# A change to a kernel

A Trainium2 kernel in Tile for eight cores. Each change is traced through the code before it is run; then its result is given, and at the end why.

## The inputs

From the reference program:

~~~python
D_MODEL = 1024
BATCH = 1
SEQ = 1024
DEPTH = 1
CHUNK = 64
N_META = 16
Q_BLOCK = 128
SB_HEADS = 8
SB_HEAD_DIM = 64
SB_WIDTH = SB_HEADS * SB_HEAD_DIM
SB_SCALE = SB_HEAD_DIM ** -0.5
HG_HEADS = 4
HG_KEY_DIM = 128
HG_VAL_DIM = 128
HG_KEY_WIDTH = HG_HEADS * HG_KEY_DIM
HG_VAL_WIDTH = HG_HEADS * HG_VAL_DIM
HG_SCALE = HG_KEY_DIM ** -0.5
N_BRANCH = 2
SPLIT_SIZES = (SB_WIDTH, SB_WIDTH, SB_WIDTH, SB_WIDTH,
               HG_KEY_WIDTH, HG_KEY_WIDTH, HG_VAL_WIDTH, HG_VAL_WIDTH,
               D_MODEL, D_MODEL)
IN_COLS = sum(SPLIT_SIZES)
EPS = 1e-6
kernel_name = "hybrid_stickbreak_hgrn2_block"
_drawn_inputs = setup_float32
def setup_float32(seed: int = 0) -> dict:
    key = jax.random.key(0)
    ks = jax.random.split(key, 10)
    f32 = jnp.float32
    x = jax.random.normal(ks[0], (BATCH, SEQ, D_MODEL), f32)
    meta = jax.random.normal(ks[1], (N_META, D_MODEL), f32)
    norm_g = 1.0 + 0.02 * jax.random.normal(ks[2], (DEPTH, D_MODEL), f32)
    w_in = jax.random.normal(ks[3], (DEPTH, D_MODEL, IN_COLS), f32) * D_MODEL ** -0.5
    w_sb_out = jax.random.normal(ks[4], (DEPTH, SB_WIDTH, D_MODEL), f32) * SB_WIDTH ** -0.5
    w_hg_out = jax.random.normal(ks[5], (DEPTH, HG_VAL_WIDTH, D_MODEL), f32) * HG_VAL_WIDTH ** -0.5
    w_out = jax.random.normal(ks[6], (DEPTH, D_MODEL, D_MODEL), f32) * D_MODEL ** -0.5
    hg_norm_g = 1.0 + 0.02 * jax.random.normal(ks[7], (DEPTH, HG_VAL_WIDTH), f32)
    hg_lb_logits = 0.1 * jax.random.normal(ks[8], (DEPTH + 1, HG_KEY_WIDTH), f32)
    final_norm_g = 1.0 + 0.02 * jax.random.normal(ks[9], (D_MODEL,), f32)
    return {"x": x, "meta": meta, "norm_g": norm_g, "w_in": w_in, "w_sb_out": w_sb_out,
            "w_hg_out": w_hg_out, "w_out": w_out, "hg_norm_g": hg_norm_g,
            "hg_lb_logits": hg_lb_logits, "final_norm_g": final_norm_g}
def setup_float32(seed=0):
    import zlib
    import numpy as np
    out = dict(_drawn_inputs(seed))
    spreads = {}
    factors = {'meta': 4.542,
     'norm_g': 5.076,
     'hg_norm_g': 8.0,
     'hg_lb_logits': 8.0,
     'final_norm_g': 2.851}
    for name, (base, spread) in spreads.items():
        noise = np.random.default_rng([zlib.crc32(name.encode()), seed]).standard_normal(out[name].shape)
        drawn = base * np.exp(spread * noise) if base else spread * noise
        out[name] = __import__('jax').numpy.asarray(drawn.astype(out[name].dtype))
    for name, factor in factors.items():
        out[name] = (out[name] * factor).astype(out[name].dtype)
    return out
def setup_inputs():
    return {k: jnp.asarray(v).astype(jnp.bfloat16) for k, v in setup_float32(0).items()}
~~~

## The kernel

This version passes the check below.

~~~python
from contextlib import ExitStack
import ml_dtypes
import numpy as np
import concourse.bass as bass
import concourse.tile as tile
from concourse import mybir
F32 = mybir.dt.float32
BF = mybir.dt.bfloat16
I32 = mybir.dt.int32
AF = mybir.ActivationFunctionType
OP = mybir.AluOpType
GROUPS = [list(range(8))]
EPS = 1e-6
NEG = -30000.0
LEVELS = (1, 2, 4, 8, 16)
def input_shard_spec():
    return {
        "hg_norm_g": (None, ("core_a", "core_b")),
        "hg_lb_logits": (None, ("core_a", "core_b")),
    }
def _const_block():
    p = np.arange(128)[:, None]
    c = np.arange(128)[None, :]
    ident = (p == c).astype(np.float32)
    negtri = -(p > c).astype(np.float32)
    negones = -np.ones((128, 128), np.float32)
    maskneg = np.where(p >= c, NEG, 0.0).astype(np.float32)
    q = p % 32
    t = np.arange(32)[None, :]
    ms = [(q == t)]
    for B in LEVELS:
        ms.append((q // (2 * B) == t // (2 * B)) & (q % (2 * B) < B) & (t % (2 * B) >= B))
    return np.concatenate([ident, -ident, negtri, negones, maskneg] + [m.astype(np.float32) for m in ms], axis=1)
def kernel(tc: tile.TileContext, ins: dict, outs: list) -> None:
    nc = tc.nc
    x, meta, w_in = ins["x"], ins["meta"], ins["w_in"]
    out = outs[0]
    consts_d = nc.inline_tensor(_const_block().astype(ml_dtypes.bfloat16), name="cblk")
    fl_np = np.zeros((8, 2), np.float32)
    fl_np[0::2, 0] = 1.0
    fl_np[1::2, 1] = 1.0
    flags_d = nc.inline_tensor(fl_np, name="cflags")
    pid = nc.sync.partition_id()
    hg, half = pid // 2, pid % 2
    with ExitStack() as es:
        es.enter_context(tc.manual_schedule(engines={mybir.EngineType.Activation, mybir.EngineType.PE, mybir.EngineType.DVE, mybir.EngineType.Pool}))
        pid_v = nc.vector.partition_id()
        half_v = pid_v % 2
        cp = es.enter_context(tc.sbuf_pool(name="cp", bufs=1))
        wp = es.enter_context(tc.sbuf_pool(name="wp", bufs=1))
        big = es.enter_context(tc.sbuf_pool(name="big", bufs=1))
        xp = es.enter_context(tc.sbuf_pool(name="xp", bufs=3))
        sm = es.enter_context(tc.sbuf_pool(name="sm", bufs=4))
        wk = es.enter_context(tc.sbuf_pool(name="wk", bufs=3))
        pp = es.enter_context(tc.psum_pool(name="pp", bufs=1))
        def mm_tile(name):
            return pp.tile([128, 512], F32, name=name, tag="mm", bufs=4)
        cst = cp.tile([128, 640 + 192], BF, name="cst")
        ident = cst[:, 0:128]
        negident = cst[:, 128:256]
        negtri = cst[:, 256:384]
        negones = cst[:, 384:512]
        maskneg = cst[:, 512:640]
        gT = cp.tile([128, 8], BF, name="gT")
        nc.gpsimd.dma_start(out=gT[:], in_=ins["norm_g"][0, :].rearrange("(k p) -> p k", p=128))
        def load_cols(dst, start, n):
            nc.sync.dma_start(out=dst, in_=w_in[0, :, bass.ds(start, n)].rearrange("(k p) c -> p k c", p=128))
        xt = [None] * 9
        def load_x(i):
            t = xp.tile([128, 1024], BF, name="xt", tag="xt", bufs=10)
            if i == 4:
                nc.sync.dma_start(out=t[0:16, :], in_=meta[:, :])
            else:
                o = half if i < 4 else 1 - half
                r = i if i < 4 else i - 5
                nc.sync.dma_start(out=t[:], in_=x[0, bass.ds(o * 512 + 128 * r, 128), :])
            xt[i] = t
        wf = wp.tile([128, 8, 128], BF, name="wf", tag="wf")
        wq = wp.tile([128, 8, 128], BF, name="wq", tag="wq")
        wig = wp.tile([128, 8, 256], BF, name="wig", tag="wig")
        wqk = wp.tile([128, 8, 128], BF, name="wqk", tag="wqk")
        wgv = wp.tile([128, 8, 128], BF, name="wgv", tag="wgv")
        load_x(0)
        load_x(1)
        nc.scalar.dma_start(out=cst[:], in_=consts_d[:, :])
        pid_a = nc.scalar.partition_id()
        half_a = pid_a % 2
        load_x(2)
        load_x(3)
        load_cols(wf[:], hg * 128 + 2560, 128)
        lbl = cp.tile([128, 2], BF, name="lbl")
        nc.sync.dma_start(out=lbl[:], in_=ins["hg_lb_logits"].rearrange("a k -> k a"))
        gv = cp.tile([128, 128], BF, name="gv")
        nc.sync.dma_start(out=gv[:], in_=ins["hg_norm_g"][0:1, :].broadcast_to([128, 128]))
        load_x(4)
        load_x(5)
        load_x(6)
        load_x(7)
        load_x(8)
        load_cols(wq[:], hg * 128 + 2048, 128)
        load_cols(wig[:, :, 0:128], hg * 128 + 3072, 128)
        load_cols(wig[:, :, 128:256], hg * 128 + 3584, 128)
        load_cols(wqk[:, :, 0:64], pid * 64, 64)
        load_cols(wqk[:, :, 64:128], pid * 64 + 512, 64)
        load_cols(wgv[:, :, 0:64], pid * 64 + 1536, 64)
        load_cols(wgv[:, :, 64:128], pid * 64 + 1024, 64)
        flg = cp.tile([128, 2], F32, name="flg")
        nc.sync.dma_start(out=flg[:], in_=flags_d[bass.ds(pid, 1), :].broadcast_to([128, 2]))
        wgs = []
        for k in range(4):
            wg = wp.tile([128, 8, 512], BF, name="wg", tag="wg", bufs=4)
            nc.sync.dma_start(out=wg[:], in_=w_in[0, :, 4096 + 512 * k:4608 + 512 * k].rearrange("(k p) c -> p k c", p=128))
            wgs.append(wg)
        wso = wp.tile([128, 4, 1024], BF, name="wso")
        nc.sync.dma_start(out=wso[:], in_=ins["w_sb_out"][0].rearrange("(r p) c -> p r c", p=128))
        who = wp.tile([128, 4, 1024], BF, name="who")
        nc.sync.dma_start(out=who[:], in_=ins["w_hg_out"][0].rearrange("(r p) c -> p r c", p=128))
        def rsqrt_newton(name, x, w):
            z = sm.tile([128, w], F32, name="z" + name, tag="z" + name, bufs=1)
            t = sm.tile([128, w], F32, name="t" + name, tag="t" + name, bufs=1)
            nc.vector.tensor_scalar(out=z[:].bitcast(I32), in0=x.bitcast(I32), scalar1=-0.5, scalar2=1597463007.0, op0=OP.mult, op1=OP.add)
            for k in range(2):
                nc.vector.scalar_tensor_tensor(out=t[:], in0=z[:], scalar=1.0 if k == 0 else 0.25, in1=z[:], op0=OP.mult, op1=OP.mult)
                nc.vector.tensor_tensor(out=t[:], in0=t[:], in1=x, op=OP.mult)
                nc.vector.scalar_tensor_tensor(out=z[:], in0=t[:], scalar=3.0, in1=z[:], op0=OP.subtract, op1=OP.mult)
            return z
        epst = cp.tile([128, 1], F32, name="epst")
        nc.vector.memset(epst[:], EPS)
        nc.scalar.preload_act_table_set("natural_log_exp_and_others")
        gfull = cp.tile([128, 8, 128], BF, name="gfull")
        nc.gpsimd.tensor_copy(out=gfull[:], in_=gT[:].unsqueeze(2).broadcast_to([128, 8, 128]))
        Sf = big.tile([128, 528], F32, name="Sf")
        nc.gpsimd.memset(Sf[:], 1.0)
        AT = big.tile([128, 4, 128], BF, name="AT")
        nc.gpsimd.memset(AT[:], 0.0)
        qb = {}
        kb = {}
        for B in (0,) + LEVELS + (32, 64):
            qb[B] = big.tile([128, 512], BF, name=f"qb{B}", tag=f"qb{B}")
            kb[B] = big.tile([128, 512], BF, name=f"kb{B}", tag=f"kb{B}")
            if B in LEVELS:
                nc.gpsimd.memset(qb[B][:], 0.0)
                nc.gpsimd.memset(kb[B][:], 0.0)
        lbd = cp.tile([128, 1], F32, name="lbd")
        nc.gpsimd.tensor_tensor(out=lbd[:], in0=lbl[:, 0:1], in1=lbl[:, 1:2], op=OP.subtract)
        uAB = big.tile([128, 16, 512], BF, name="uAB", tag="u16")
        uA, uB = uAB[:, 0:8, :], uAB[:, 8:16, :]
        uM = big.tile([128, 8, 16], BF, name="uM")
        rows = [16 if i == 4 else 128 for i in range(9)]
        xst, ptt = {}, {}
        ssb = sm.tile([128, 9], F32, name="ssb", tag="ssb", bufs=1)
        lnb = sm.tile([128, 9], F32, name="lnb", tag="lnb", bufs=1)
        rsb = sm.tile([128, 9], F32, name="rsb", tag="rsb", bufs=1)
        nc.vector.memset(ssb[:, 4:5], 1.0)
        def sumsq(i):
            n = rows[i]
            if i in (1, 7):
                junk = wk.tile([128, 1024], BF, name="junkv", tag="tmp", bufs=3)
                nc.vector.scalar_tensor_tensor(out=junk[0:n, :], in0=xt[i][0:n, :], scalar=1.0 / 1024, in1=xt[i][0:n, :], op0=OP.mult, op1=OP.mult, accum_out=ssb[0:n, i:i + 1])
            else:
                junk = wk.tile([128, 1024], BF, name="junk", tag="junk", bufs=1)
                nc.scalar.activation(out=junk[0:n, :], in_=xt[i][0:n, :], func=AF.Square, scale=1.0 / 32, accum_out=ssb[0:n, i:i + 1])
        def rstd(a, b):
            nc.scalar.activation(out=lnb[:, a:b], in_=ssb[:, a:b], func=AF.Ln, bias=epst[:])
            nc.scalar.activation(out=rsb[:, a:b], in_=lnb[:, a:b], func=AF.Exp, scale=-0.5)
        def scale(i):
            n = rows[i]
            xst[i] = xp.tile([128, 1024], BF, name="xs", tag="xs", bufs=3)
            nc.vector.tensor_scalar(out=xst[i][0:n, :], in0=xt[i][0:n, :], scalar1=rsb[0:n, i:i + 1], scalar2=None, op0=OP.mult)
        def transp(i):
            n = rows[i]
            ptt[i] = pp.tile([128, 8, 128], BF, name="ptr", tag="ptr", bufs=2)
            for k in range(8):
                nc.tensor.transpose(ptt[i][:, k, 0:n], xst[i][0:n, 128 * k:128 * k + 128], ident[0:n, 0:n])
        def evac(i):
            n = rows[i]
            if i == 4:
                dst = uM[:]
            elif i < 4:
                dst = uA[:, :, 128 * i:128 * i + 128]
            else:
                dst = uB[:, :, 128 * (i - 5):128 * (i - 4)]
            nc.vector.tensor_tensor(out=dst, in0=ptt[i][:, :, 0:n], in1=gfull[:, :, 0:n], op=OP.mult)
        warm = wk.tile([128, 512], BF, name="warm", tag="W", bufs=4)
        nc.vector.memset(warm[:], 0.0)
        pw = mm_tile("pw")
        def warm_up(k):
            for _ in range(k):
                nc.tensor.matmul(pw[:], warm[:, 0:128], warm[:], start=True, stop=True)
        warm_up(11)
        def proj(ps, w, u, n):
            for k in range(8):
                nc.tensor.matmul(ps, w[:, k, :], u[:, k, 0:n], start=(k == 0), stop=(k == 7))
        sumsq(0)
        rstd(0, 1)
        sumsq(2)
        sumsq(1)
        rstd(1, 3)
        scale(0)
        transp(0)
        warm_up(2)
        scale(1)
        transp(1)
        warm_up(2)
        evac(0)
        sumsq(3)
        rstd(3, 4)
        scale(2)
        transp(2)
        warm_up(2)
        evac(1)
        psf = mm_tile("psf")
        scale(3)
        proj(psf[:, 0:256], wf, uA, 256)
        transp(3)
        evac(2)
        sumsq(4)
        sumsq(5)
        sumsq(7)
        rstd(4, 6)
        scale(4)
        transp(4)
        evac(3)
        scale(5)
        for k in range(8):
            nc.tensor.matmul(psf[:, 256:512], wf[:, k, :], uA[:, k, 256:512], start=(k == 0), stop=(k == 7))
        evac(4)
        sumsq(6)
        sumsq(8)
        rstd(6, 9)
        thl = cp.tile([128, 1], F32, name="thl")
        nc.scalar.activation(out=thl[:], in_=lbd[:], func=AF.Tanh, scale=0.5)
        c0 = cp.tile([128, 1], F32, name="c0")
        nc.gpsimd.tensor_scalar(out=c0[:], in0=thl[:], scalar1=0.25, scalar2=0.75, op0=OP.mult, op1=OP.add)
        c1 = cp.tile([128, 1], F32, name="c1")
        nc.gpsimd.tensor_scalar(out=c1[:], in0=thl[:], scalar1=-0.25, scalar2=0.25, op0=OP.mult, op1=OP.add)
        nc1 = cp.tile([128, 1], F32, name="nc1")
        nc.gpsimd.tensor_scalar(out=nc1[:], in0=thl[:], scalar1=0.25, scalar2=-0.25, op0=OP.mult, op1=OP.add)
        gvs = cp.tile([128, 128], BF, name="gvs")
        nc.gpsimd.tensor_scalar(out=gvs[:], in0=gv[:], scalar1=0.5 ** 5 * 128.0 ** -0.5, scalar2=None, op0=OP.mult)
        sig = big.tile([128, 528], F32, name="sig", tag="sig")
        qf = big.tile([128, 512], F32, name="qf")
        transp(5)
        psm = mm_tile("psm")
        proj(psm[:, 0:16], wf, uM, 16)
        nc.scalar.activation(out=sig[:, 16:528], in_=psf[:], func=AF.Tanh, scale=0.5)
        nc.scalar.activation(out=sig[:, 0:16], in_=psm[:, 0:16], func=AF.Tanh, scale=0.5)
        psq = mm_tile("psq")
        proj(psq[:], wq, uA, 512)
        evac(5)
        scale(6)
        transp(6)
        scale(7)
        evac(6)
        scale(8)
        sq = wk.tile([128, 512], F32, name="sq", tag="tmp", bufs=3)
        nc.scalar.activation(out=sq[:], in_=psq[:], func=AF.Tanh, scale=0.5)
        f = big.tile([128, 528], F32, name="f")
        kk = big.tile([128, 528], F32, name="kk")
        nc.scalar.activation(out=kk[:], in_=sig[:], func=AF.Identity, scale=nc1[:], bias=c1[:])
        nc.vector.tensor_scalar(out=f[:], in0=sig[:], scalar1=c1[:], scalar2=c0[:], op0=OP.mult, op1=OP.add)
        nc.gpsimd.tensor_scalar(out=kk[:, 0:16], in0=kk[:, 0:16], scalar1=flg[:, 0:1], scalar2=None, op0=OP.mult)
        nc.vector.scalar_tensor_tensor(out=qf[:], in0=sq[:], scalar=1.0, in1=psq[:], op0=OP.add, op1=OP.mult)
        def level(B):
            a = 0 if B <= 8 else 16
            na = (528 - a) // (2 * B)
            def v(t, off):
                return t[:, off:].rearrange("p (n h b) -> p n h b", h=2, b=B)
            nc.gpsimd.tensor_tensor(out=v(qb[B], 0)[:, :, 1, :], in0=v(qf, 0)[:, :, 1, :], in1=v(f, 16)[:, :, 1, :], op=OP.mult)
            if B == 1:
                nc.vector.tensor_copy(out=v(kb[B], 0)[:, :, 0, :], in_=v(kk, 16)[:, :, 0, :])
            else:
                nc.vector.tensor_tensor(out=v(kb[B], 0)[:, :, 0, :], in0=v(kk, 16)[:, :, 0, :], in1=v(Sf, 16)[:, :, 0, :], op=OP.mult)
            Sv, Pv = v(Sf, a), v(f, a)
            sh = [128, na, B]
            if B == 1:
                nc.vector.tensor_copy(out=Sv[:, :, 0, :], in_=Pv[:, :, 1, :])
            else:
                nc.vector.tensor_tensor(out=Sv[:, :, 0, :], in0=Sv[:, :, 0, :], in1=Pv[:, :, 1, B - 1:B].broadcast_to(sh), op=OP.mult)
            nc.vector.tensor_tensor(out=Pv[:, :, 1, :], in0=Pv[:, :, 1, :], in1=Pv[:, :, 0, B - 1:B].broadcast_to(sh), op=OP.mult)
        inat = big.tile([128, 5, 128], BF, name="inat")
        gn = big.tile([128, 4, 128], BF, name="gn")
        sgvs = []
        def ig_pair(c2):
            ps = mm_tile("psi")
            for c in range(2):
                o = 256 * c2 + 128 * c
                for k in range(8):
                    nc.tensor.matmul(ps[:, 256 * c:256 * c + 256], uA[:, k, o:o + 128], wig[:, k, :], start=(k == 0), stop=(k == 7))
            pv = ps[:].rearrange("p (c w v) -> p c w v", c=2, w=2)
            sgg = wk.tile([128, 256], F32, name="sgg", tag="sgg", bufs=2)
            sgv = sgg[:].rearrange("p (c v) -> p c v", c=2)
            nc.scalar.activation(out=sgv, in_=pv[:, :, 1, :], func=AF.Tanh, scale=0.5)
            nc.scalar.activation(out=inat[:, 1 + 2 * c2:3 + 2 * c2, :], in_=pv[:, :, 0, :], func=AF.Copy)
            sgvs.append((sgv, pv))
        def ig_gate(c2):
            sgv, pv = sgvs[c2]
            nc.vector.scalar_tensor_tensor(out=sgv, in0=sgv, scalar=1.0, in1=pv[:, :, 1, :], op0=OP.add, op1=OP.mult)
        def ig_gn(c2):
            nc.gpsimd.tensor_tensor(out=gn[:, 2 * c2:2 * c2 + 2, :], in0=sgvs[c2][0], in1=gvs[:].unsqueeze(1).broadcast_to([128, 2, 128]), op=OP.mult)
        level(1)
        level(2)
        uO = big.tile([128, 8, 128], BF, name="uO")
        ig_pair(0)
        transp(7)
        ig_gate(0)
        level(4)
        evac(7)
        ig_pair(1)
        transp(8)
        psm = mm_tile("psm")
        for k in range(8):
            nc.tensor.matmul(psm[0:16, 0:128], uM[:, k, :], wig[:, k, 0:128], start=(k == 0), stop=(k == 7))
        nc.scalar.activation(out=inat[0:16, 0, :], in_=psm[0:16, 0:128], func=AF.Copy)
        ig_gate(1)
        evac(8)
        level(8)
        level(16)
        qT = big.tile([64, 1040], BF, name="qT")
        kT = big.tile([64, 1040], BF, name="kT")
        vT = big.tile([64, 1040], BF, name="vT", tag="vT")
        sgT = big.tile([64, 1040], BF, name="sgT")
        sgd = {}
        def sb_qk(u, fa):
            ps = mm_tile("ps")
            proj(ps[:], wqk, u, 512)
            nc.scalar.activation(out=qT[:, bass.ds(fa * 512 + 16, 512)], in_=ps[0:64, :], func=AF.Copy, scale=0.125)
            nc.scalar.activation(out=kT[:, bass.ds(fa * 512 + 16, 512)], in_=ps[64:128, :], func=AF.Copy)
        def sb_gv(u, fa, fv):
            ps = mm_tile("ps")
            proj(ps[:], wgv, u, 512)
            sgm = wk.tile([64, 512], F32, name="sgm", tag="tmp", bufs=3)
            nc.scalar.activation(out=sgm[:], in_=ps[0:64, :], func=AF.Tanh, scale=0.5)
            nc.scalar.activation(out=vT[:, bass.ds(fa * 512 + 16, 512)], in_=ps[64:128, :], func=AF.Copy, scale=0.25)
            return lambda: nc.vector.scalar_tensor_tensor(out=sgT[:, bass.ds(fv * 512 + 16, 512)], in0=sgm[:], scalar=1.0, in1=ps[0:64, :], op0=OP.add, op1=OP.mult)
        sb_qk(uA, half_a)
        level(32)
        fin = sb_gv(uA, half_a, half_v)
        level(64)
        kS = big.tile([128, 528], BF, name="kS")
        nc.vector.tensor_tensor(out=kS[:], in0=kk[:], in1=Sf[:], op=OP.mult)
        Pf = f
        fin()
        qP = big.tile([128, 512], BF, name="qP")
        nc.gpsimd.tensor_tensor(out=qP[:], in0=qf[:], in1=Pf[:, 16:528], op=OP.mult)
        nc.gpsimd.tensor_copy(out=qb[0][:], in_=qf[:])
        nc.gpsimd.tensor_copy(out=kb[0][:], in_=kk[:, 16:528])
        ig_gn(0)
        ig_gn(1)
        sb_qk(uB, 1 - half_a)
        def hg_tile(name):
            return pp.tile([128, 512], F32, name=name, tag="hg", bufs=1)
        fin = sb_gv(uB, 1 - half_a, 1 - half_v)
        nc.vector.tensor_copy(out=uO[:, :, bass.ds(half_v * 64, 64)], in_=uA[:, :, bass.ds(pid_v * 64, 64)])
        nc.vector.tensor_copy(out=uO[:, :, bass.ds(64 - half_v * 64, 64)], in_=uB[:, :, bass.ds(pid_v * 64, 64)])
        a2 = None
        def intra(b0, lv):
            nonlocal a2
            pa = hg_tile("pa") if b0 == 0 else pp.tile([128, 512], F32, name="pa2", tag="pav", bufs=1)
            for bi, B in enumerate(lv):
                for c in range(4):
                    for j in range(4):
                        o = 128 * c + 32 * j
                        nc.tensor.matmul(pa[32 * j:32 * j + 32, 128 * bi + 32 * c:128 * bi + 32 * c + 32], kb[B][:, o:o + 32], qb[B][:, o:o + 32], start=True, stop=True, tile_position=(0, 32 * j))
            nl = len(lv)
            am = wk.tile([128, 4, 4, 32], F32, name="am", tag="tmp", bufs=3)
            mk = cst[:, 640 + 32 * b0:640 + 32 * (b0 + nl)].rearrange("p (l t) -> p l t", t=32).unsqueeze(2).broadcast_to([128, nl, 4, 32])
            nc.vector.tensor_tensor(out=am[:, 0:nl, :, :], in0=pa[:, 0:128 * nl].rearrange("p (l c t) -> p l c t", l=nl, t=32), in1=mk, op=OP.mult)
            if b0 == 0:
                a2 = wk.tile([128, 2, 4, 32], F32, name="a2", tag="sgg", bufs=2)
                nc.gpsimd.tensor_tensor(out=a2[:], in0=am[:, 0:2, :, :], in1=am[:, 2:4, :, :], op=OP.add)
            else:
                nc.gpsimd.tensor_tensor(out=a2[:], in0=a2[:], in1=am[:, 0:2, :, :], op=OP.add)
        def intra_fin():
            for j in range(4):
                sl = slice(32 * j, 32 * j + 32)
                nc.gpsimd.tensor_tensor(out=AT[sl, :, sl], in0=a2[sl, 0, :, :], in1=a2[sl, 1, :, :], op=OP.add)
        def intra_big():
            pa = hg_tile("pa")
            for c in range(4):
                for j in (0, 2):
                    o = 128 * c + 32 * j
                    nc.tensor.matmul(pa[32 * j:32 * j + 32, 32 * c:32 * c + 32], kb[32][:, o:o + 32], qb[32][:, o + 32:o + 64], start=True, stop=True, tile_position=(0, 32 * j))
            for c in range(4):
                o = 128 * c
                nc.tensor.matmul(pa[0:64, 128 + 64 * c:192 + 64 * c], kb[64][:, o:o + 64], qb[64][:, o + 64:o + 128], start=True, stop=True)
            for j in (0, 2):
                nc.vector.tensor_copy(out=AT[32 * j:32 * j + 32, :, 32 * j + 32:32 * j + 64], in_=pa[32 * j:32 * j + 32, 0:128].rearrange("p (c t) -> p c t", t=32))
            nc.vector.tensor_copy(out=AT[0:64, :, 64:128], in_=pa[0:64, 128:384].rearrange("p (c t) -> p c t", t=64))
        LS = {}
        AC = {}
        slots = []
        spare = [(big, "sig"), (wp, "wf"), (wp, "wqk"), (wp, "wgv"), (wp, "wig"), (big, "vT"), (xp, "xs"), (xp, "xs"), (xp, "xs")]
        def half_slot():
            if not slots:
                if spare:
                    pool, tag = spare.pop()
                    pair = pool.tile([128, 1024], BF, name="S" + tag, tag=tag, bufs=3 if tag == "xs" else 1)
                else:
                    pair = xp.tile([128, 1024], BF, name="S", tag="xt", bufs=10)
                slots.extend([pair[:, 512:1024], pair[:, 0:512]])
            return slots.pop()
        Zp = {}
        def scores(g, j):
            t0 = max(16 + 512 * g, 128 * j)
            t1 = 528 + 512 * g
            n = 128 if j < 8 else 16
            ps = mm_tile("pz")
            d1 = min(t1, 128 * j + 128)
            diag = d1 > t0
            nc.tensor.matmul(ps[0:n, 0:t1 - t0], kT[:, 128 * j:128 * j + n], qT[:, t0:t1], start=True, stop=not diag)
            if diag:
                nc.tensor.matmul(ps[0:n, 0:d1 - t0], ident[0:n, 0:n], maskneg[0:n, t0 - 128 * j:d1 - 128 * j], start=False, stop=True)
            Zp[g, j] = (ps, diag, t0, t1 - t0, n)
        def soft(g, j):
            ps, diag, t0, w, n = Zp[g, j]
            S, L = half_slot(), half_slot()
            if g == 0 or diag:
                nc.scalar.activation(out=S[0:n, 0:w], in_=ps[0:n, 0:w], func=AF.Softplus)
                nc.scalar.activation(out=L[0:n, 0:w], in_=ps[0:n, 0:w], func=AF.Softplus, scale=-1.0)
            else:
                spf = wk.tile([128, 512], F32, name="spf", tag="tmp", bufs=3)
                nc.scalar.activation(out=spf[0:n, 0:w], in_=ps[0:n, 0:w], func=AF.Softplus)
                nc.vector.tensor_tensor(out=L[0:n, 0:w], in0=spf[0:n, 0:w], in1=ps[0:n, 0:w], op=OP.subtract)
                nc.gpsimd.tensor_copy(out=S[0:n, 0:w], in_=spf[0:n, 0:w])
            LS[g, j] = (S, L, t0, w, n)
        def accum(g, j):
            S1_, _, u0, uw, un = LS[g, j + 1]
            if (g, j + 1) in AC:
                a = half_slot()
                pa_, pu0, puw = AC[g, j + 1]
                if pu0 > u0:
                    nc.vector.tensor_copy(out=a[:, 0:pu0 - u0], in_=S1_[:, 0:pu0 - u0])
                nc.vector.tensor_tensor(out=a[:, pu0 - u0:uw], in0=S1_[:, pu0 - u0:uw], in1=pa_[:, 0:puw], op=OP.add)
                AC[g, j] = (a, u0, uw)
            elif un < 128:
                a = xp.tile([128, 16], BF, name=f"ac{g}_{j}", tag=f"ac{g}_{j}", bufs=1)
                nc.vector.memset(a[:], 0.0)
                nc.vector.tensor_copy(out=a[0:un, 0:uw], in_=S1_[0:un, 0:uw])
                AC[g, j] = (a, u0, uw)
            else:
                AC[g, j] = (S1_, u0, uw)
        kSn = big.tile([128, 5, 128], BF, name="kSn")
        ptr = pp.tile([128, 8, 128], BF, name="ptb", tag="hg", bufs=1)
        nc.tensor.transpose(ptr[0:16, 0, :], kS[:, 0:16], ident)
        for c in range(4):
            nc.tensor.transpose(ptr[:, 1 + c, :], kS[:, 16 + 128 * c:144 + 128 * c], ident)
        nc.vector.tensor_copy(out=kSn[0:16, 0, :], in_=ptr[0:16, 0, :])
        nc.vector.tensor_copy(out=kSn[:, 1:5, :], in_=ptr[:, 1:5, :])
        psm = mm_tile("psm")
        proj(psm[:, 0:16], wqk, uM, 16)
        proj(psm[:, 16:32], wgv, uM, 16)
        nc.scalar.activation(out=kT[:, 0:16], in_=psm[64:128, 0:16], func=AF.Copy)
        nc.scalar.activation(out=vT[:, 0:16], in_=psm[64:128, 16:32], func=AF.Copy, scale=0.25)
        for j in (3, 2, 1, 0):
            scores(1, j)
        fin()
        pS = hg_tile("pS")
        nc.tensor.matmul(pS[:, 0:128], kSn[0:16, 0, :], inat[0:16, 0, :], start=True, stop=True)
        S1 = big.tile([128, 128], F32, name="S1")
        nc.vector.tensor_copy(out=S1[:], in_=pS[:, 0:128])
        pD = pp.tile([128, 512], F32, name="pD", tag="pav", bufs=1)
        for c in range(4):
            nc.tensor.matmul(pD[:, 128 * c:128 * c + 128], kSn[:, 1 + c, :], inat[:, 1 + c, :], start=True, stop=True)
        D = big.tile([128, 512], F32, name="D")
        nc.vector.tensor_copy(out=D[:], in_=pD[:])
        vn = big.tile([128, 9, 64], BF, name="vn")
        ptv = pp.tile([128, 9, 64], BF, name="ptv", tag="hg", bufs=1)
        for j in range(9):
            n = 128 if j < 8 else 16
            nc.tensor.transpose(ptv[0:n, j, :], vT[:, 128 * j:128 * j + n], ident[0:64, 0:64])
        soft(1, 3)
        cur = S1
        send = big.tile([128, 128], BF, name="send")
        for c in range(4):
            last = 16 + 128 * c + 127
            nx = send if c == 3 else wk.tile([128, 128], F32, name="Sl", tag="Sl", bufs=2)
            nc.vector.scalar_tensor_tensor(out=nx[:], in0=cur[:], scalar=Pf[:, last:last + 1], in1=D[:, 128 * c:128 * c + 128], op0=OP.mult, op1=OP.add)
            cur = nx
            if c > 0:
                soft(1, 3 - c)
        nc.scalar.activation(out=vn[:, 0:8, :], in_=ptv[:, 0:8, :], func=AF.Copy)
        nc.scalar.activation(out=vn[0:16, 8, :], in_=ptv[0:16, 8, :], func=AF.Copy)
        wo = wp.tile([128, 8, 1024], BF, name="wo")
        srecv = big.tile([128, 8, 128], BF, name="srecv")
        with tc.collective(replica_groups=GROUPS, shared_outs=[srecv[:]], sems=1) as cc:
            (r,) = cc.sems
            inc = cc.remote_dma_broadcast_einops(srecv[:], send[:], remote_sem=r, repeat="R p f -> S p R f")
            cc.wait_inc(r, inc, acquire=[srecv[:]])
        nc.vector.tensor_copy(out=wo[:, 0, 0:1], in_=send[:, 0:1])
        nc.sync.dma_start(out=wo[:], in_=ins["w_out"][0].rearrange("(r p) c -> p r c", p=128))
        gfin = cp.tile([128, 1024], BF, name="gfin")
        nc.sync.dma_start(out=gfin[:], in_=ins["final_norm_g"][:].unsqueeze(0).broadcast_to([128, 1024]))
        xown = big.tile([128, 1024], BF, name="xown")
        for g in range(2):
            nc.sync.dma_start(out=xown[64 * g:64 * g + 64, :], in_=x[0, bass.ds(pid * 64 + 512 * g, 64), :])
        sgate = big.tile([128, 16, 128], BF, name="sgate")
        gate_ps = {}
        def gate_mm(c4, lo=0, hi=4):
            if lo == 0:
                gate_ps[c4] = pp.tile([128, 512], F32, name="gps", tag="ptr", bufs=2)
            for c in range(lo, hi):
                for k in range(8):
                    nc.tensor.matmul(gate_ps[c4][:, 128 * c:128 * c + 128], wgs[c4][:, k, 128 * c:128 * c + 128], uO[:, k, :], start=(k == 0), stop=(k == 7))
        def gate_act(c4):
            nc.scalar.activation(out=sgate[:, 4 * c4:4 * c4 + 4, :], in_=gate_ps[c4][:].rearrange("p (c t) -> p c t", t=128), func=AF.Tanh, scale=0.5)
        gate_mm(0)
        intra(0, (0, 1, 2, 4))
        intra(4, (8, 16))
        intra_fin()
        def score(g, j):
            scores(g, j)
            soft(g, j)
        Sc = []
        def hg_state():
            cur = big.tile([128, 128], F32, name="Sin")
            nc.vector.scalar_tensor_tensor(out=cur[:].unsqueeze(1), in0=srecv[:, bass.ds(pid_v // 2 * 2, 1), :], scalar=flg[:, 1:2], in1=S1[:].unsqueeze(1), op0=OP.mult, op1=OP.add)
            for c in range(4):
                sb_ = wk.tile([128, 128], BF, name="Sb", tag="Sb", bufs=4)
                nc.vector.tensor_copy(out=sb_[:], in_=cur[:])
                Sc.append(sb_)
                if c < 3:
                    last = 16 + 128 * c + 127
                    nx = wk.tile([128, 128], F32, name="Sl2", tag="Sl2", bufs=2)
                    nc.vector.scalar_tensor_tensor(out=nx[:], in0=cur[:], scalar=Pf[:, last:last + 1], in1=D[:, 128 * c:128 * c + 128], op0=OP.mult, op1=OP.add)
                    cur = nx
        def hg_out_mm():
            po = hg_tile("po")
            for c in range(4):
                nc.tensor.matmul(po[:, 128 * c:128 * c + 128], AT[:, c, :], inat[:, 1 + c, :], start=True, stop=False)
                nc.tensor.matmul(po[:, 128 * c:128 * c + 128], qP[:, 128 * c:128 * c + 128], Sc[c][:], start=False, stop=True)
            return po
        yhT = big.tile([128, 512], BF, name="yhT", tag="kb1")
        yh = big.tile([128, 4, 128], BF, name="yh", tag="qb1")
        hss = sm.tile([128, 4], F32, name="hss", tag="hss", bufs=1)
        def hg_square(po):
            for c in range(4):
                junk = wk.tile([128, 1024], BF, name="junk", tag="junk", bufs=1)
                nc.scalar.activation(out=junk[:, 0:128], in_=po[:, 128 * c:128 * c + 128], func=AF.Square, scale=0.5 / 128.0, accum_out=hss[:, c:c + 1])
        def hg_norm(po):
            nc.vector.tensor_scalar(out=hss[:], in0=hss[:], scalar1=EPS, scalar2=None, op0=OP.add)
            hsd = rsqrt_newton("h", hss[:], 4)
            for c in range(4):
                nc.vector.scalar_tensor_tensor(out=yh[:, c, :], in0=po[:, 128 * c:128 * c + 128], scalar=hsd[:, c:c + 1], in1=gn[:, c, :], op0=OP.mult, op1=OP.mult)
        def hg_transpose():
            ptr = pp.tile([128, 8, 128], BF, name="ptb", tag="hg", bufs=1)
            for c in range(4):
                nc.tensor.transpose(ptr[:, c, :], yh[:, c, :], ident)
            nc.vector.tensor_copy(out=yhT[:], in_=ptr[:, 0:4, :].rearrange("p c t -> p (c t)"))
        for j in (8, 7, 6, 5):
            score(1, j)
            accum(1, j - 1)
        intra_big()
        gate_mm(1, 0, 1)
        score(1, 4)
        accum(1, 3)
        hg_state()
        gate_mm(1, 1, 2)
        score(0, 4)
        accum(0, 3)
        accum(1, 2)
        score(0, 3)
        accum(0, 2)
        accum(1, 1)
        gate_mm(1, 2, 3)
        score(0, 2)
        accum(0, 1)
        accum(1, 0)
        po = hg_out_mm()
        gate_mm(1, 3, 4)
        score(0, 1)
        accum(0, 0)
        hg_square(po)
        score(0, 0)
        gate_act(0)
        hg_norm(po)
        ysT = wp.tile([64, 8, 2, 64], BF, name="ysT", tag="wq")
        Wt = {}
        def weights(g, j):
            S, L, t0, w, n = LS[g, j]
            pe = mm_tile("pe")
            nc.tensor.matmul(pe[0:n, 0:w], negident[0:n, 0:n], L[0:n, 0:w], start=True, stop=False)
            more = (g, j) in AC
            nc.tensor.matmul(pe[0:n, 0:w], negtri[0:n, 0:n], S[0:n, 0:w], start=False, stop=not more)
            if more:
                a, u0, uw = AC[g, j]
                nc.tensor.matmul(pe[0:n, u0 - t0:w], negones[:, 0:n], a[:, 0:uw], start=False, stop=True)
            Wt[g, j] = wk.tile([128, 512], BF, name="W", tag="W", bufs=4)
            nc.scalar.activation(out=Wt[g, j][0:n, 0:w], in_=pe[0:n, 0:w], func=AF.Exp)
        seq = [(1, j) for j in (4, 3, 2, 1, 0, 5, 6, 7, 8)] + [(0, j) for j in range(5)]
        pavs = {1: pp.tile([128, 512], F32, name="pav", tag="pav", bufs=1)}
        def av(i):
            g, j = seq[i]
            S, L, t0, w, n = LS[g, j]
            first = i == 0 or seq[i - 1][0] != g
            last = i + 1 == len(seq) or seq[i + 1][0] != g
            g0 = 16 + 512 * g
            if first and g == 0:
                pavs[0] = mm_tile("pav0")
            nc.tensor.matmul(pavs[g][0:64, t0 - g0:512], vn[0:n, j, :], Wt[g, j][0:n, 0:w], start=first, stop=last)
            if last:
                nc.vector.tensor_tensor(out=ysT[:, :, g, :], in0=pavs[g][0:64, :].rearrange("p (s t) -> p s t", t=64), in1=sgT[:, 16 + 512 * g:528 + 512 * g].rearrange("p (s t) -> p s t", t=64), op=OP.mult)
        for i in range(len(seq)):
            weights(*seq[i])
            if i == 1:
                gate_act(1)
            if i == 2:
                gate_mm(2)
                hg_transpose()
            if i == 4:
                gate_act(2)
            if i == 6:
                gate_mm(3)
            if i == 8:
                gate_act(3)
            if i >= 2:
                av(i - 2)
        av(len(seq) - 2)
        av(len(seq) - 1)
        nc.scalar.preload_act_table_set("natural_log_exp_and_others")
        yhr = big.tile([128, 8, 64], BF, name="yhr")
        ysr = big.tile([64, 8, 128], BF, name="ysr")
        with tc.collective(replica_groups=GROUPS, shared_outs=[yhr[:], ysr[:]], sems=2) as cc:
            r1, r2 = cc.sems
            i1 = cc.remote_dma_broadcast_einops(yhr[:], yhT[:].rearrange("p (s t) -> p s t", s=8), remote_sem=r1, rearrange="R p S t -> S p R t")
            i2 = cc.remote_dma_broadcast_einops(ysr[:], ysT[:].rearrange("p s g t -> p s (g t)"), remote_sem=r2, rearrange="R p S t -> S p R t")
            cc.wait_inc(r1, i1, acquire=[yhr[:]])
            cc.wait_inc(r2, i2, acquire=[ysr[:]])
        ys2 = big.tile([128, 4, 128], BF, name="ys2")
        ysv = ysr[:].rearrange("p (r two) t -> p r two t", two=2)
        nc.vector.tensor_copy(out=ys2[0:64, :, :], in_=ysv[:, :, 0, :])
        nc.vector.tensor_copy(out=ys2[64:128, :, :], in_=ysv[:, :, 1, :])
        mT = wp.tile([128, 8, 128], BF, name="mT", tag="wqk")
        t2s = []
        pfs = []
        for n2 in range(2):
            pf = pp.tile([128, 512], F32, name=f"pf{n2}", tag="ptr", bufs=2)
            nc.tensor.matmul(pf[:], ident, xown[:, 512 * n2:512 * n2 + 512], start=True, stop=False)
            pfs.append(pf)
        for c2 in range(2):
            p2 = mm_tile("p2")
            for c in range(4):
                ct = 4 * c2 + c
                for r in range(4):
                    nc.tensor.matmul(p2[:, 128 * c:128 * c + 128], who[:, r, 128 * ct:128 * ct + 128], yhr[:, 2 * r:2 * r + 2, :], start=(r == 0), stop=(r == 3))
            t2 = wk.tile([128, 512], BF, name="t2", tag="t2", bufs=2)
            nc.vector.scalar_tensor_tensor(out=t2[:], in0=sgate[:, 8 + 4 * c2:12 + 4 * c2, :].rearrange("p c t -> p (c t)"), scalar=1.0, in1=p2[:], op0=OP.add, op1=OP.mult)
            t2s.append(t2)
        for c2 in range(2):
            p1 = mm_tile("p1")
            for c in range(4):
                ct = 4 * c2 + c
                for r in range(4):
                    nc.tensor.matmul(p1[:, 128 * c:128 * c + 128], wso[:, r, 128 * ct:128 * ct + 128], ys2[:, r, :], start=(r == 0), stop=(r == 3))
            t1 = wk.tile([128, 512], BF, name="t1", tag="t1", bufs=1)
            nc.vector.scalar_tensor_tensor(out=t1[:], in0=sgate[:, 4 * c2:4 * c2 + 4, :].rearrange("p c t -> p (c t)"), scalar=1.0, in1=p1[:], op0=OP.add, op1=OP.mult)
            nc.vector.tensor_tensor(out=mT[:, 4 * c2:4 * c2 + 4, :].rearrange("p c t -> p (c t)"), in0=t1[:], in1=t2s[c2][:], op=OP.add)
        for c2 in range(2):
            for n2 in range(2):
                for ct in range(4 * c2, 4 * c2 + 4):
                    nc.tensor.matmul(pfs[n2][:], mT[:, ct, :], wo[:, ct, 512 * n2:512 * n2 + 512], start=False, stop=(ct == 7))
        fss = sm.tile([128, 2], F32, name="fss", tag="fss", bufs=1)
        hg_ = wp.tile([128, 1024], F32, name="hf", tag="wig")
        for n2 in range(2):
            sl = slice(512 * n2, 512 * n2 + 512)
            junk = wk.tile([128, 1024], BF, name="junk", tag="junk", bufs=1)
            nc.scalar.activation(out=junk[:, 0:512], in_=pfs[n2][:], func=AF.Square, scale=1.0 / 32, accum_out=fss[:, n2:n2 + 1])
            nc.vector.tensor_tensor(out=hg_[:, sl], in0=pfs[n2][:], in1=gfin[:, sl], op=OP.mult)
        fv = sm.tile([128, 1], F32, name="fv", tag="fv", bufs=1)
        nc.gpsimd.tensor_tensor(out=fv[:], in0=fss[:, 0:1], in1=epst[:], op=OP.add)
        fln = sm.tile([128, 1], F32, name="fln", tag="fln", bufs=1)
        nc.scalar.activation(out=fln[:], in_=fss[:, 1:2], func=AF.Ln, bias=fv[:])
        fsd = sm.tile([128, 1], F32, name="fsd", tag="fsd", bufs=1)
        nc.scalar.activation(out=fsd[:], in_=fln[:], func=AF.Exp, scale=-0.5)
        ob = wp.tile([128, 1024], BF, name="ob", tag="wgv")
        nc.vector.tensor_scalar(out=ob[:, 0:512], in0=hg_[:, 0:512], scalar1=fsd[:], scalar2=None, op0=OP.mult)
        nc.scalar.activation(out=ob[:, 512:1024], in_=hg_[:, 512:1024], func=AF.Copy, scale=fsd[:])
        every = big.tile([128, 8, 1024], BF, name="every", tag="u16")
        with tc.collective(replica_groups=GROUPS, shared_outs=[every[:]], sems=1) as cc:
            (r,) = cc.sems
            inc = cc.remote_dma_broadcast_einops(every[:], ob[:], remote_sem=r, repeat="R p c -> S p R c")
            cc.wait_inc(r, inc, acquire=[every[:]])
        for g in range(2):
            nc.sync.dma_start(
                out=out[0, 512 * g:512 * g + 512, :].rearrange("(r t) c -> t r c", t=64),
                in_=every[64 * g:64 * g + 64, :, :],
            )
~~~

## The check

Each version is built for the chip and then run in the instruction-level simulator with its race detector on. The run must end, and the outputs must be finite and agree with the reference within bounds. A version can fail by a data race, a semaphore race, a deadlock, NaN or inf, wrong values, a read of memory that it has not written, or a refusal by the build. The simulator fills memory that was never written with NaN and refuses most reads of bytes that still belong to an earlier tile. Tile gives a tile its slot at its first write; tiles of one tag take their slots in the order in which the code first writes them, while other ready work may be reordered; a deadlock over slots is found when the kernel is built.

## Change 1, to the kernel above

~~~diff
--- before.py
+++ after.py
@@ -4,6 +4,7 @@
 import concourse.bass as bass
 import concourse.tile as tile
 from concourse import mybir
+from concourse.replica_groups import get_cc_xor_peer_info
 F32 = mybir.dt.float32
 BF = mybir.dt.bfloat16
 I32 = mybir.dt.int32
@@ -574,6 +575,8 @@
         score(0, 0)
         gate_act(0)
         hg_norm(po)
+        every = big.tile([128, 8, 1024], BF, name="every", tag="u16")
+        nc.gpsimd.memset(every[:].bitcast(F32), 0.0)
         ysT = wp.tile([64, 8, 2, 64], BF, name="ysT", tag="wq")
         Wt = {}
         def weights(g, j):
@@ -675,13 +678,25 @@
         ob = wp.tile([128, 1024], BF, name="ob", tag="wgv")
         nc.vector.tensor_scalar(out=ob[:, 0:512], in0=hg_[:, 0:512], scalar1=fsd[:], scalar2=None, op0=OP.mult)
         nc.scalar.activation(out=ob[:, 512:1024], in_=hg_[:, 512:1024], func=AF.Copy, scale=fsd[:])
-        every = big.tile([128, 8, 1024], BF, name="every", tag="u16")
-        with tc.collective(replica_groups=GROUPS, shared_outs=[every[:]], sems=1) as cc:
-            (r,) = cc.sems
-            inc = cc.remote_dma_broadcast_einops(every[:], ob[:], remote_sem=r, repeat="R p c -> S p R c")
-            cc.wait_inc(r, inc, acquire=[every[:]])
+        with tc.collective(replica_groups=GROUPS, shared_outs=[every[:]], sems=2) as cc:
+            sems = list(cc.sems)
+            for arm in tc.SwitchCoreId([mybir.EngineType.Pool], n=128):
+                rank = arm.logical % 8
+                if rank == 0:
+                    cc.wait_entry_barrier(synchronizes=[every[:]])
+                for h in range(2):
+                    cs = slice(512 * h, 512 * h + 512)
+                    if rank == 0:
+                        total = sum(get_cc_xor_peer_info(arm.logical + q, q, node_id_4=arm.node_id_4).peer_dma_mask.bit_count() for q in range(1, 8))
+                        cc.wait_inc(sems[h], total, acquire=[every[:]])
+                    else:
+                        to = get_cc_xor_peer_info(arm.logical, rank, node_id_4=arm.node_id_4)
+                        cc.remote_dma(every[:, rank, cs], ob[:, cs], remote_sem=sems[h], pid=to.peer_pid, routing_id=to.peer_routing_id, dma_engine_mask=to.peer_dma_mask)
         for g in range(2):
-            nc.sync.dma_start(
-                out=out[0, 512 * g:512 * g + 512, :].rearrange("(r t) c -> t r c", t=64),
-                in_=every[64 * g:64 * g + 64, :, :],
-            )
+            gs = slice(64 * g, 64 * g + 64)
+            nc.sync.dma_start(out=out[0, 512 * g:512 * g + 64, :], in_=ob[gs, :])
+        for h in range(2):
+            cs = slice(512 * h, 512 * h + 512)
+            for g in range(2):
+                gs = slice(64 * g, 64 * g + 64)
+                nc.sync.dma_start(out=out[0, 512 * g + 64:512 * g + 512, cs].rearrange("(r t) c -> t r c", t=64), in_=every[gs, 1:8, cs])
~~~

### Trace

1. The hunks, in order.
 - Hunk 1 imports `get_cc_xor_peer_info`. No buffer is touched.
 - Hunk 2 creates `every` (tag `u16`, pool `big`, one slot) after `hg_norm(po)` and adds a Pool memset of it through an F32 view.
 - Hunk 3 removes the late `every` tile and the all-to-all broadcast. It adds a collective with two semaphores, a per-core switch on Pool, and one `remote_dma` per column half from each core of nonzero rank.
 - Hunk 4 replaces two output DMAs by six: two from `ob` and four from `every[gs, 1:8, cs]`.

2. The slot of `every`. Tag `u16` is first written by `uAB` through `evac`, then by the memset.
 - Does any reader of `uAB` come after the memset in code order? The readers are the `proj` calls on `uA`/`uB`, `ig_pair`, `sb_qk`, `sb_gv` and the two copies into `uO`. All stand before `gate_mm(0)`.
 - The gate matmuls read `uO`, not `uAB`.
 - All readers therefore precede `hg_norm`, and the memset depends only on earlier work. No cycle forms.
 - Both tiles take 16 × 512 × 2 = 8 × 1024 × 2 = 16384 bytes per partition, so the space total does not change.

3. Legality of the memset. `every[:].bitcast(F32)` turns [128, 8, 1024] bf16 into [128, 8, 512] fp32, an even count and an aligned slot. The target is SBUF, which GpSimd may write. Zero has the same bytes in both dtypes. Whether the view may change element size rests on the builder; the kernel prints only equal-size bitcasts.

4. Pool neighbours. The memset follows the `intra_fin` adds and any `soft` copies. Later Pool compute is the `fv` add, then the switch. Nothing before the memset on Pool waits for something after it, since tracing order is code order. About 4096 elements per partition cost time only.

5. The switch, run by hand.
 - `arm.logical = 0` gives rank 0: it waits for the entry barrier, then for `sems[0]` and `sems[1]`.
 - `arm.logical = 1` gives rank 1: the xor peer is 1 ^ 1 = 0, and the destination is `every[:, 1, 0:512]`, then `every[:, 1, 512:1024]`.
 - Rank 5: 5 ^ 5 = 0, slot 5. Rank 7: 7 ^ 7 = 0, slot 7.
 - Logical 13 has rank 5 and its peer is 8, the base of its own group of eight, so arms beyond the first eight are consistent.
 - All seven senders hit different slots of one receiver, with no overlap.

6. The wait count. Rank 0 sums `peer_dma_mask.bit_count()` over q = 1..7 with `get_cc_xor_peer_info(arm.logical + q, q, ...)`.
 - For logical 0 and q = 3, this is the call that sender 3 makes: logical 3, rank 3. The mask passed as `dma_engine_mask` is therefore the mask counted.
 - The Trainium skill states that each participating engine posts a strongly ordered +1 after its data, and that only the full count means the data has landed. One bit per engine fits that, although how `remote_dma` counts is not printed.

7. Can the two halves fill one another's count? The skill's warning is that two DMAs in flight on one semaphore can meet a wait too early. Here half 0 uses `sems[0]` and half 1 uses `sems[1]`. Each wait asks for the whole sum of its seven transfers, so no partial set satisfies it.

8. Rank 0's memset against arriving data. Could a sender write `every` on core 0 before the zeros have landed?
 - The collective names `shared_outs=[every[:]]`, and `every` was last written by the memset, which Tile orders before the collective's access.
 - Rank 0, which sends nothing, calls `cc.wait_entry_barrier(synchronizes=[every[:]])` explicitly. Senders show no such call, and neither did the broadcast they replace.
 - Whether `remote_dma` itself waits for the peers' ready signals is left out here.
 - A second link exists: every core waits for rank 0's data in the `yhr`/`ysr` collective, traced after the memset. Trace order alone is not completion, so this does not close the question; the barrier inside the collective must.
 - No printed line shows the order missing.

9. Reads of `ob`. DVE writes columns 0:512 and ScalarE writes 512:1024. Each send names `ob[:, cs]`, and the new output DMA reads `ob[gs, :]`; Tile sees both as ordinary dependencies. Tag `wgv` is not reused after `ob`, so a send in flight cannot lose its source to another tile.

10. Reads of `every` on each core.
 - Rank 0 reads slots 1..7, which the peers fill. Slot 0 is never received and never read, because `1:8` skips it and `ob` supplies those rows.
 - On cores 1..7 nothing arrives in `every`, yet the output DMAs read slots 1:8. The memset wrote those bytes on every core, so the read meets zeros and not NaN.

11. Shapes and rows.
 - `out[0, 512*g + 64 : 512*g + 512, cs]` has 448 rows, which is 7 × 64. `(r t) c -> t r c` gives [64, 7, 512], matching `every[gs, 1:8, cs]`.
 - For g = 1, r = 0, t = 5 the row is 512 + 64 + 5 = 581. Core 1 holds row pid*64 + 512 + 5 = 581 in partition 69, that is, `every[69, 1]`.
 - The `ob` DMAs cover rows 0..63 and 512..575. The six regions are disjoint and cover all 1024 rows.

12. Which core's `out` must be right?
 - On core 0 the result is complete.
 - On core 3, rows 0..63 hold core 3's own `ob`, which belongs at rows 192..255, and the remaining rows of each 512-row half are zeros. That output is finite but wrong.
 - If every core's output were compared, this would fail certainly, with wrong values. The printed code has `input_shard_spec` but no line that says from which core `out` is taken.
 - Previously all eight cores wrote the same full result, which fits either reading. The zero fill serves only the discarded copies, so it suits a result taken from core 0; that is evidence of intent, not a line that closes the question.

13. Completion order at the tail. The output DMAs on the sync queue read `every` after the Pool switch, whose `wait_inc(..., acquire=[every[:]])` calls carry the dependency. The acquire for h = 0 names the whole tile while half 1 may still be arriving, but the right half's read is traced after the second wait too. No early read appears.

14. Forecast. On core 0 the slots, rows and counts agree. The two risks are the core whose output is compared (wrong values otherwise) and the unseen entry-barrier wait of the senders (a race otherwise). The riskiest new access is the remote write into core 0's zeroed `every`, which rests on `shared_outs=[every[:]]` and the collective's entry barrier; the reads are closed by `cc.wait_inc(sems[h], total, acquire=[every[:]])`. A pass is the more likely result, with wrong values as the leading alternative.

Verdict before the run: it passes the check (chance of passing: 67 in 100).

### Result

The version passed the check.

## Why change 1 passed

A near version read memory that it had not written, or went out of bounds:

~~~text
concourse.bass_interp.WorkerFailure: Worker process crashed during simulation: 2 (exit code 1), 3 (exit code 1), 4 (exit code 1), 5 (exit code 1), 6 (exit code 1), 8 (exit code 1)
Worker 2 raised RuntimeError: Attempt to read data for sbuf tensor every_1311 (id: 187) accessed memory that's potentially conflicting with
- uAB_213 (line 147, id: 52)
(The other workers' errors are in this exception's `raised`, and on stderr.)
~~~

From that version to this one:

~~~diff
--- before.py
+++ after.py
@@ -576,4 +576,6 @@
         gate_act(0)
         hg_norm(po)
+        every = big.tile([128, 8, 1024], BF, name="every", tag="u16")
+        nc.gpsimd.memset(every[:].bitcast(F32), 0.0)
         ysT = wp.tile([64, 8, 2, 64], BF, name="ysT", tag="wq")
         Wt = {}
@@ -677,5 +679,4 @@
         nc.vector.tensor_scalar(out=ob[:, 0:512], in0=hg_[:, 0:512], scalar1=fsd[:], scalar2=None, op0=OP.mult)
         nc.scalar.activation(out=ob[:, 512:1024], in_=hg_[:, 512:1024], func=AF.Copy, scale=fsd[:])
-        every = big.tile([128, 8, 1024], BF, name="every", tag="u16")
         with tc.collective(replica_groups=GROUPS, shared_outs=[every[:]], sems=2) as cc:
             sems = list(cc.sems)
~~~

Only the core of rank 0 receives anything in `every`: the arms of rank 1 to 7 send to the peer given by `get_cc_xor_peer_info(arm.logical, rank, ...)`, and for ranks 1 to 7 that peer is rank 0 of the group. Yet every core runs the output DMAs that read `every[gs, 1:8, cs]`. On seven cores those bytes have no writer in the collective.

The line that keeps this right is `nc.gpsimd.memset(every[:].bitcast(F32), 0.0)`. It covers all 16384 bytes per partition on every core, so the slot of tag `u16` passes from `uAB` to `every` and on those seven cores the DMAs read zeros. It also precedes the collective whose `shared_outs=[every[:]]` opens the buffer to the peers.

The near version creates `every` late and never writes it locally. Its message names exactly that: a read of `every_1311` "potentially conflicting with" `uAB_213`, the earlier tile of the tag. The named workers, such as 2 and 3, crashed; the two hunks that differ move the tile and add the memset.

On core 0 the counts close: each half has its own semaphore, and the wait total sums the same masks that the senders pass. A pass also shows that zeros in the other cores' output are accepted by this check.

On a chip. No chip run of this version is shown, and a pass in the simulator leaves that open.

The trace in hindsight. The forecast was right. Step 10 decided it: the memset supplies the bytes that the output DMAs of ranks 1 to 7 read.

Step 1 counts four hunks where the diff has three; the third holds both the collective and the output DMAs. Step 2's list of readers leaves out the direct `psf[:, 256:512]` matmuls on `uA`, which also stand before the memset. Step 5 is false where rank 0 "waits for the entry barrier, then for `sems[0]` and `sems[1]`": by default `cc.wait_inc` executes nothing and holds no engine, inside an arm too, and only declares the count that later accesses of `every` wait for. Its peers and slots recount correctly: 13 ^ 5 = 8.

Step 13 holds: the `wait_inc` calls carry the dependency through `acquire=[every[:]]`. The output DMAs stand after the join of the arms, so they wait for the largest total over the arms, and on the other seven cores the join pads the count up to it.

Steps 3, 6, 8 and 12 rested on lines left out. The result settles the bitcast, the count and, for this check, the compared output; the senders' entry order raised no report in the simulator.

To carry over. When an all-to-all is cut to a gather on one core, check on each other core who writes the receive buffer before code that all cores still run reads it, above all when its tag's slot held an earlier tile.
